# A change to a kernel

A Trainium2 kernel in Tile for eight cores. Each change is traced through the code before it is run; then its result is given, and at the end why.

## The inputs

From the reference program:

~~~python
D_MODEL = 1024
BATCH = 1
SEQ = 512
DEPTH = 2
GRID_W = 64
HEAD_DIM = 64
A_HEADS = 8
A_KV_HEADS = 2
B_HEADS = 8
B_KV_HEADS = 2
C_HEADS = D_MODEL // HEAD_DIM
Q_BLOCK = 128
WINDOW = 128
NA_KH = 8
NA_KW = 16
MEM_TOKENS = 256
MEM_HEADS = 4
MEM_HEAD_DIM = D_MODEL // MEM_HEADS
D_FF = 256 * ((8 * D_MODEL // 3 + 255) // 256)
ROPE_THETA = 10000.0
LN_EPS = 1e-5
RMS_EPS = 1e-6
ALPHA = (2.0 * DEPTH) ** 0.25
BETA = (8.0 * DEPTH) ** -0.25
N_EVEN = (DEPTH + 1) // 2
N_ODD = DEPTH // 2
A_Q = A_HEADS * HEAD_DIM
A_KV = A_KV_HEADS * HEAD_DIM
B_Q = B_HEADS * HEAD_DIM
B_KV = B_KV_HEADS * HEAD_DIM
AB_IN = A_Q + 2 * A_KV + B_Q + 2 * B_KV
AB_OUT = (A_HEADS + B_HEADS) * HEAD_DIM
AB_SPLITS = [A_Q, A_Q + A_KV, A_Q + 2 * A_KV, A_Q + 2 * A_KV + B_Q, A_Q + 2 * A_KV + B_Q + B_KV]
C_WIDTH = C_HEADS * HEAD_DIM
kernel_name = "hybrid_axial_window_neighbourhood_encoder"
_drawn_inputs = setup_float32
def setup_float32(seed: int = 0) -> dict:
    key = jax.random.key(0)
    ks = jax.random.split(key, 20)
    nrm = jax.random.normal
    f32 = jnp.float32
    d_sc = D_MODEL ** -0.5
    return {
        "x": nrm(ks[0], (BATCH, SEQ, D_MODEL), f32),
        "mem": nrm(ks[1], (BATCH, MEM_TOKENS, D_MODEL), f32),
        "ln_g": 1.0 + 0.02 * nrm(ks[2], (DEPTH, 4, D_MODEL), f32),
        "ln_b": 0.02 * nrm(ks[3], (DEPTH, 4, D_MODEL), f32),
        "ffn_w_gate": nrm(ks[4], (DEPTH, 2, D_MODEL, D_FF), f32) * d_sc,
        "ffn_w_up": nrm(ks[5], (DEPTH, 2, D_MODEL, D_FF), f32) * d_sc,
        "ffn_w_down": nrm(ks[6], (DEPTH, 2, D_FF, D_MODEL), f32) * (D_FF ** -0.5) * BETA,
        "ab_w_in": nrm(ks[7], (N_EVEN, D_MODEL, AB_IN), f32) * d_sc,
        "ab_w_out": nrm(ks[8], (N_EVEN, AB_OUT, D_MODEL), f32) * (AB_OUT ** -0.5) * BETA,
        "ab_q_gain": 1.0 + 0.02 * nrm(ks[9], (N_EVEN, HEAD_DIM), f32),
        "ab_k_gain": 1.0 + 0.02 * nrm(ks[10], (N_EVEN, HEAD_DIM), f32),
        "ab_sink": 0.5 * nrm(ks[11], (N_EVEN, B_HEADS), f32),
        "c_w_in": nrm(ks[12], (N_ODD, D_MODEL, 3 * C_WIDTH), f32) * d_sc,
        "c_w_out": nrm(ks[13], (N_ODD, C_WIDTH, D_MODEL), f32) * (C_WIDTH ** -0.5) * BETA,
        "c_rpb": 0.1 * nrm(ks[14], (N_ODD, C_HEADS, 2 * NA_KH - 1, 2 * NA_KW - 1), f32),
        "mem_w_q": nrm(ks[15], (DEPTH, D_MODEL, D_MODEL), f32) * d_sc,
        "mem_w_kv": nrm(ks[16], (DEPTH, D_MODEL, 2 * D_MODEL), f32) * d_sc,
        "mem_w_o": nrm(ks[17], (DEPTH, D_MODEL, D_MODEL), f32) * d_sc * BETA,
    }
def setup_float32(seed=0):
    import zlib
    import numpy as np
    out = dict(_drawn_inputs(seed))
    spreads = {}
    factors = {'ab_q_gain': 8.0, 'ab_k_gain': 8.0, 'ab_sink': 8.0, 'c_rpb': 8.0}
    for name, (base, spread) in spreads.items():
        noise = np.random.default_rng([zlib.crc32(name.encode()), seed]).standard_normal(out[name].shape)
        drawn = base * np.exp(spread * noise) if base else spread * noise
        out[name] = __import__('jax').numpy.asarray(drawn.astype(out[name].dtype))
    for name, factor in factors.items():
        out[name] = (out[name] * factor).astype(out[name].dtype)
    return out
def setup_inputs():
    return {k: jnp.asarray(v).astype(jnp.bfloat16) for k, v in setup_float32(0).items()}
~~~

## The kernel

This version passes the check below. Parts that the changes do not touch are left out, as marked.

~~~python
import numpy as np
import ml_dtypes
import concourse.bass as bass
import concourse.tile as tile
from concourse import mybir
BF = mybir.dt.bfloat16
F32 = mybir.dt.float32
AF = mybir.ActivationFunctionType
OP = mybir.AluOpType
AX = mybir.AxisListType
NPBF = ml_dtypes.bfloat16
G8 = [list(range(8))]
ALPHA = 4.0 ** 0.25
NEG = -1e30
FCH = [(0, 128), (128, 128), (256, 96)]
# ... lines 16 to 31 left out
def _tables():
    s = np.arange(512)
    hf, rr, t = s // 256, (s % 256) // 32, s % 32
# ... lines 35 to 43 left out
    trig = np.stack([cosT, sinT], 1).astype(np.float32)
# ... lines 45 to 66 left out
HOP = 0.14
class Engine:
    def __init__(self, sched, name, eng):
        self.s, self.n, self.e = sched, name, eng
# ... lines 71 to 76 left out
        return call
class Sched:
    def __init__(self):
        self.ev, self.tok, self.tasks, self.n = {}, {}, [], 0
        self.free = {"PE": 0.0, "ACT": 0.0, "DVE": 0.0, "POOL": 0.0}
# ... lines 82 to 88 stand in the diff
        r = self.ring.setdefault((id(pool), name), [])
        r.append(self.key(t[:]))
        if len(r) > bufs:
            old = r[-1 - bufs]
            self.rd[r[-1]] = max(self.rd.get(old, 0.0), self.wr.get(old, 0.0))
        return t
    @staticmethod
    def key(x):
        return x.tensor.name
    def note(self, eng, op, a, k):
        out = k.get("out", a[0] if a and hasattr(a[0], "tensor") else None)
        accum = k.get("accum_out")
        ins = [v for n, v in enumerate(a) if n and hasattr(v, "tensor")]
# ... lines 102 to 105 left out
        if eng == "PE":
            rhs = ins[-1]
            cost = max(0.027, width(rhs if op == "matmul" else out) * 0.00052)
            if k.get("tile_position") and out.shape[0] == 32:
                cost /= 4
        else:
            w = max(width(v) for v in ins + [out] if v.shape[0] > 1) if ins else 8
            if eng == "ACT":
                cost = 0.055 + w * 0.00083
                if op == "activation":
                    cost += 0.04 + (0.19 if accum is not None else 0.0)
            else:
                fast = op == "tensor_scalar" and w >= 128 and ins[0].tensor.dtype == BF
                cost = 0.065 + w * (0.00036 if fast else 0.00105)
        at = max(self.free[eng], self.seg)
        for v in ins:
            n = self.key(v)
            if n not in self.banks:
                e, t = self.wr.get(n, (eng, 0.0)) if isinstance(self.wr.get(n), tuple) else (eng, self.wr.get(n, 0.0))
                at = max(at, t)
# ... lines 126 to 131 stand in the diff
        for v in ins:
            m = self.key(v)
            self.rd[m] = max(self.rd.get(m, 0.0), end)
        self.end = max(self.end, end)
    def add(self, prio, gen, at=0.0):
        self.n += 1
        self.tasks.append({"prio": prio, "n": self.n, "at": at, "need": None, "kind": "v", "gen": gen, "dep": 0.0})
    def spawn(self, gen, prio=None):
        self.add(self.cur["prio"] if prio is None else prio, gen, self.end + HOP)
    def sig(self, ev, delay=0.0):
        self.ev[ev] = max(self.end, self.seg) + HOP + delay
    def release(self, tok):
        self.tok[tok].append(max(self.end, self.seg) + HOP)
    def _start(self, t):
        at = t["at"]
        if t["need"]:
            kind, name = t["need"]
            if kind == "w":
                if name not in self.ev:
                    return None
                at = max(at, self.ev[name])
            else:
                if not self.tok[name]:
                    return None
                at = max(at, min(self.tok[name]))
        eng = {"P": "PE", "p": "PE", "A": "ACT", "a": "ACT", "D": "DVE", "d": "DVE"}.get(t["kind"])
# ... lines 158 to 189 left out
def kernel(tc, ins, outs):
# ... lines 191 to 205 left out
    ):
# ... lines 207 to 210 left out
        def bulk(out, in_):
            ins_ = nc.sync.dma_start(out=out, in_=in_)
            back = 2 if int(np.prod(out.shape)) > 200000 else 3
            if len(paced) >= back:
                tc.add_manual_dep(ins_.ins, paced[-back].name, mybir.DependencyInfo(mybir.DependencyClass.Sync, mybir.DependencyReason.DATA), reason="paced load")
# ... lines 216 to 218 left out
        ident, aI, hI, anti, ones, swp, blk, xpm = (mats[:, i, :] for i in range(8))
        xin = []
        for j in range(4):
            if j % 2 == 0:
                xpair = ap.tile([128, 8, 256], BF, name="rv%d" % (j // 2), bufs=1)
            xt = xpair[:].rearrange("p a b -> p (a b)")[:, (j % 2) * 1024:(j % 2) * 1024 + 1024]
            nc.scalar.dma_start(out=xt, in_=ins["x"][0].rearrange("(r j q) d -> j r q d", r=8, j=4)[j])
            xin.append(xt)
        def load_ffn(l, i):
            ld = nc.sync.dma_start if (l, i) == (0, 0) else bulk
            wgu = fp.tile([128, 8, 704], BF, name="wgu")
            wd = fp.tile([128, 3, 1024], BF, name="wd")
            g = ins["ffn_w_gate"][l, i].rearrange("(c p) f -> p c f", p=128)
# ... lines 232 to 240 stand in the diff
        lnrow = cp.tile([128, 128], BF, name="lnrow")
        nc.sync.dma_start(out=lnrow[0:64, :], in_=ins["ln_g"].rearrange("l i (c p) -> (l i c) p", p=128))
        nc.sync.dma_start(out=lnrow[64:128, :], in_=ins["ln_b"].rearrange("l i (c p) -> (l i c) p", p=128))
        eps = cp.tile([128, 1], F32, name="eps")
        nc.vector.memset(eps[:], 1e-5)
        def load_mem(l):
            ld = bulk
            wq = wp.tile([128, 8, 256], BF, name="mwq")
            wk = wp.tile([128, 8, 256], BF, name="mwk")
            wv = wp.tile([128, 8, 256], BF, name="mwv")
            wo = wp.tile([128, 2, 1024], BF, name="mwo")
            kv = ins["mem_w_kv"][l].rearrange("(c p) f -> p c f", p=128)
            h = (pid // 2) * 256
            qv = ins["mem_w_q"][l].rearrange("(c p) f -> p c f", p=128)
            ov = ins["mem_w_o"][l].rearrange("(c p) f -> p c f", p=128)
            for c in (0, 4):
                ld(out=wk[:, c:c + 4], in_=kv[:, c:c + 4, bass.ds(h, 256)])
            for c in (0, 4):
                ld(out=wq[:, c:c + 4], in_=qv[:, c:c + 4, :])
            for c in (0, 4):
                ld(out=wv[:, c:c + 4], in_=kv[:, c:c + 4, bass.ds(h + 1024, 256)])
            for c in range(2):
                ld(out=wo[:, c:c + 1], in_=ov[:, c:c + 1, :])
            return wq, wk, wv, wo
        memin = cp.tile([128, 1024], BF, name="memin")
        bulk(out=memin[:], in_=ins["mem"][0])
        memw = load_mem(0)
        wab = wp.tile([128, 8, 384], BF, name="wab")
# ... lines 269 to 275 left out
        trig = cp.tile([128, 2, 512], F32, name="trig")
# ... lines 277 to 288 left out
        S = Sched()
# ... lines 290 to 296 left out
        S.keep_warm = keep_warm
        def ptile(shape, dt):
            return pb.tile(shape, dt, name="bank", bufs=7)
        def ttile(shape, dt, name, bufs=3):
            return S.alloc(tp, shape, dt, name, bufs)
        def copy(dst, src, scale=None):
            if S.free["ACT"] < S.free["DVE"]:
                if scale is None:
                    act.copy(dst, src)
                else:
                    act.mul(dst, src, scale)
            elif scale is None:
                dve.tensor_copy(dst, src)
            else:
                dve.tensor_scalar(dst, src, scale, None, op0=OP.mult)
        def evac(dst, src, ev, scale=None):
            yield "v"
# ... lines 314 to 320 stand in the diff
        lngb = cp.tile([128, 2, 8, 8], F32, name="lngb")
        rope = cp.tile([128, 4, 512], F32, name="rope")
        gq = cp.tile([128, 4], F32, name="gq")
        repsv = cp.tile([128, 1], F32, name="repsv")
        nc.vector.memset(repsv[0:64, :], 1e-6)
        nc.vector.memset(repsv[64:128, :], 1.0)
        memT = cp.tile([128, 8, 128], BF, name="memT")
        nsink = cp.tile([128, 1], F32, name="nsink")
        sinkf = cp.tile([128, 1], F32, name="sinkf")
        aall = [wp.tile([128, 8, 512], BF, name="aall%d" % n) for n in range(2)]
        ball = [wp.tile([128, 8, 512], BF, name="ball%d" % n) for n in range(2)]
        state = {"memw": memw}
# ... lines 333 to 337 left out
        def setup_ln():
            yield ("w", "ln")
            yield ("t", "bk")
            yield "p"
            tps = ptile([128, 4, 128], BF)
            pe.transpose(tps[:, 0, :], lnrow[:], ident)
            yield "V"
            dve.tensor_copy(lngb[:].rearrange("p a b c -> p (a b c)"), tps[:, 0, :])
            S.release("bk")
        def setup_rope():
            yield ("w", "trig")
            dve.tensor_scalar(gq[:, 0:2], gains[:, 0:2], 0.125, None, op0=OP.mult)
            dve.tensor_copy(gq[:, 2:4], gains[:, 2:4])
# ... lines 351 to 357 stand in the diff
            yield ("w", "xin%d" % j)
            hf, R0 = j // 2, (j % 2) * 4
            for cc in range(2):
                yield ("t", "bk")
                yield "p"
                ps = ptile([128, 4, 4, 32], F32)
                for c in range(4):
                    pe.matmul(ps[:, c].rearrange("p a b -> p (a b)"), xin[j][:, (cc * 4 + c) * 128:(cc * 4 + c + 1) * 128], xpm, start=True, stop=True)
                S.spawn(evac(xT[hf][:, R0:R0 + 4, cc * 4:cc * 4 + 4, :].rearrange("p R c t -> p c R t"), ps[:], "xj%d%d" % (j, cc)))
        def own_x(hf):
            for j in (2 * hf, 2 * hf + 1):
                for cc in range(2):
# ... lines 370 to 377 left out
        def get_ready(stream, *dsts, sems):
            with tc.collective(replica_groups=G8, shared_outs=list(dsts), sems=sems, stream=stream) as cc:
                cc.wait_entry_barrier(synchronizes=[])
            opened[stream] = cc
        def exchange(stream, n, dst, src, flat=None, **pattern):
            cc = opened[stream]
            inc = cc.remote_dma_broadcast_einops(dst if flat is None else flat, src, remote_sem=cc.sems[n], **pattern)
            if stream[0] != "m":
                cc.wait_inc(cc.sems[n], inc, acquire=[dst])
# ... lines 387 to 392 left out
        def open_stage(stage, hf):
            rv = state["rv", hf] = ap.tile([128, 8, 256], BF, name="rv%d" % hf, bufs=1)
            if stage == 5:
                al = state["al", hf] = dp.tile([8, 32, 1024], BF, name="al%d" % hf)
                get_ready("s%d" % hf, rv[:], al[:], sems=2)
            else:
                xn = state["xn", hf] = ap.tile([128, 8, 8, 32], BF, name="xT%d" % hf)
                get_ready("s%d" % hf, rv[:], flat3(xn), sems=2)
# ... lines 401 to 405 left out
        def norm(z, l, i, hf):
            sq = ttile([128, 8, 32], BF, "sq%d" % hf, 1)
            m2 = ttile([128, 32], F32, "m2%d" % hf, 1)
# ... lines 409 to 425 left out
            xn = ap.tile([128, 8, 32], BF, name="xr%d" % hf, bufs=3)
            dve.tensor_tensor(out=xn[:], in0=t[:], in1=lngb[:, 1, l * 4 + i, :].unsqueeze(2).broadcast_to([128, 8, 32]), op=OP.add)
            xres[hf] = xn
        def norm_plain(z, l, i, hf):
# ... lines 430 to 432 left out
            m2 = ttile([128, 32], F32, "m2%d" % hf, 1)
# ... lines 434 to 458 left out
            xn = ap.tile([128, 8, 32], BF, name="xr%d" % hf, bufs=3)
            dve.tensor_tensor(out=xn[:], in0=t[:], in1=lngb[:, 1, l * 4 + i, :].unsqueeze(2).broadcast_to([128, 8, 32]), op=OP.add)
            xres[hf] = xn
        def centre(xn, hf, ev):
            yield ("t", "bk")
            yield "P"
            mu = ptile([128, 32], F32)
            for c in range(8):
                pe.matmul(mu[:], ones, xn[:, c, :], start=(c == 0), stop=(c == 7))
            xc = ap.tile([128, 8, 32], BF, name="xc%d" % hf)
            yield "D"
            dve.tensor_tensor(out=xc[:], in0=xn[:], in1=mu[:].unsqueeze(1).broadcast_to([128, 8, 32]), op=OP.subtract)
            S.release("bk")
            xcen[hf] = xc
            S.sig(ev)
        def centre_w(w, ev, done, after=None):
            if after:
# ... lines 476 to 489 stand in the diff
            xn = xres[hf]
            S.spawn(centre(xn, hf, "xcm%d_%d" % (l, hf)), S.cur["prio"] + 0.1)
            yield ("t", "bk")
            yield "P"
            sv = ptile([128, 256], F32)[:]
            for c in range(8):
                for h in range(4):
                    pe.matmul(sv.rearrange("p (a b) -> p a b", a=2)[32 * h:32 * h + 32], xn[:, c, :], aall[c // 4][:, 2 * h:2 * h + 2, (c % 4) * 128:(c % 4) * 128 + 128], start=(c == 0), stop=(c == 7), tile_position=(0, 32 * h))
            nm = ttile([128, 2], F32, "mnm%d" % hf, 1)
            p = ttile([128, 256], BF, "msp%d" % hf, 1)
            yield "D"
# ... lines 501 to 525 left out
        def chain(stage, l, li, hf):
# ... lines 527 to 532 left out
            rv = state["rv", hf]
            z = ptile([128, 256], F32)[:]
            pe.matmul(z, aI, (xcen if stage else xres)[hf][:].rearrange("p c t -> p (c t)"), start=True, stop=False)
            for r in range(8):
                pe.matmul(z, ident if mixer else hI, rv[:, r, :], start=False, stop=(r == 7))
            yield from (norm if stage else norm_plain)(z, l, li, hf)
            if mixer:
                yield ("w", "ball%d" % l)
                z = yield from mem_half(l, hf)
                S.sig("memdone%d_%d" % (l, hf))
                yield from norm(z, l, 2, hf)
            if stage == 5:
                yield from emit_out(xres[hf], hf)
            else:
                yield "V"
# ... lines 548 to 554 stand in the diff
                yield ("t", "bk")
                yield "p"
                ps = ptile([128, 2, 8, 32], F32)
                for k in range(2):
                    c = c2 * 2 + k
                    for n, (w, r) in enumerate(pairs):
                        pe.matmul(ps[:, k].rearrange("p a b -> p (a b)"), w[:, c * 128:(c + 1) * 128], r, start=(n == 0), stop=(n == len(pairs) - 1))
                S.spawn(evac(send[:, :, c2 * 2:c2 * 2 + 2, :].rearrange("p R c t -> p c R t"), ps[:], "sd%d_%d_%d" % (stage, hf, c2)))
            for c2 in range(4):
                yield ("w", "sd%d_%d_%d" % (stage, hf, c2))
# ... lines 565 to 567 left out
        def silu_exp(g, e):
            act.activation(e, g, AF.Exp, scale=-1.0)
            yield "A"
            act.activation(e, e, AF.Ln, bias=1.0)
            yield "A"
            act.activation(e, e, AF.Exp, scale=-1.0)
        def silu(g, u, e, dst, ev, up, toks):
            yield "a"
            yield from silu_exp(g, e)
            yield ("w", up)
            yield "D"
            dve.tensor_tensor(out=e, in0=e, in1=g, op=OP.mult)
            dve.tensor_tensor(out=dst, in0=e, in1=u, op=OP.mult)
# ... lines 581 to 586 stand in the diff
            if stage == 0:
                yield ("w", "w00")
                if hf:
                    yield ("w", "xr1")
# ... lines 591 to 629 stand in the diff
                yield ("w", "h%d_%d_%d" % (stage, hf, k))
            for k in range(3):
                yield ("w", "wd%d%d%d" % (l, i, k))
            yield from out_proj([(wd[:fn, k, :], h[:fn, k, :]) for k, (f0, fn) in enumerate(FCH)], stage, hf)
            S.sig("dn%d_%d" % (stage, hf))
        def mempre(l):
# ... lines 636 to 638 left out
            wq, wk, wv, wo = state["memw"]
            if l == 0:
                for cc in range(2):
                    yield ("t", "bk")
                    yield "p"
                    ps = ptile([128, 4, 128], BF)
                    for c in range(4):
                        pe.transpose(ps[:, c, :], memin[:, (cc * 4 + c) * 128:(cc * 4 + c + 1) * 128], ident)
# ... lines 647 to 696 stand in the diff
                yield ("w", "memdone0_0")
                yield ("w", "memdone0_1")
                yield ("w", "sent3_1")
                open_push()
            for n in range(4):
                cc = n % 2
                if cc == 0:
                    total = 0
                yield ("w", "sa%d_%d" % (l, n))
                yield ("w", (("sent1_1", "sent1_1", "sent1_1", "sent1_1"), ("sent3_1", "sr3_0", "sr3_0", "sent4_1"))[l][n])
                total += exchange("m%d" % (n // 2), 0, (aall if n < 2 else ball)[cc][:], sas[n][:], repeat="R p f -> S p R f")
                if cc == 1:
                    opened["m%d" % (n // 2)].wait_inc(opened["m%d" % (n // 2)].sems[0], total, acquire=[t[:] for t in (aall, ball)[n // 2]])
            S.sig("ball%d" % l, 5.0)
# ... lines 711 to 716 left out
        def ab_qk(n, hf):
# ... lines 718 to 727 left out
            xb = ttile([128, 256], BF, "xb", 2)
            sq = ttile([128, 256], BF, "rsq", 2)
            m1 = ttile([128, 256], F32, "m1")
            yield "V"
            act.copy(xb[:], ps[:])
            act.activation(sq[:], ps[:], AF.Square)
            dve.tensor_tensor(out=m1[:], in0=ps[:], in1=rope[:, 2 * n, hs], op=OP.mult)
            S.release("bk")
            yield ("t", "bk")
            yield "P"
            pw = ptile([128, 2, 256], F32)
# ... lines 739 to 745 stand in the diff
            dve.tensor_tensor(out=m2[:], in0=pw[:, 0, :], in1=rope[:, 2 * n + 1, hs], op=OP.mult)
            S.release("bk")
            dve.tensor_tensor(out=m1[:], in0=m1[:], in1=m2[:], op=OP.add)
            yield "V"
            dve.tensor_tensor(out=dst[:, hs], in0=m1[:], in1=rs[:], op=OP.mult)
            S.sig("qk%d%d_1" % (n, hf))
        def ab_v(hf):
            yield ("w", "x1_%d" % hf)
            yield ("w", "wab")
# ... lines 755 to 853 left out
        def c_unit(hf, jj, hd):
# ... lines 855 to 892 left out
            for kc in range(2):
                pe.matmul(po[rs, :], mx["vc"][:, vis[kc], rs], pT[:, kc, :], start=(kc == 0), stop=(kc == 1), tile_position=(0, 64 * hd))
            yield "V"
            copy(mx["oT", hf][rs, jj * 128:jj * 128 + 128], po[rs, :])
            S.release("u")
            S.release("bk")
            S.sig("o%d%d%d_4" % (hf, jj, hd))
        def centre_ffn(l, i, at, after, prio=60):
            S.ev["lw%d%d" % (l, i)] = at
            for k, (f0, fn) in enumerate(FCH):
                S.add(prio, centre_w(ffw[l, i][1][:fn, k, :], "lw%d%d" % (l, i), "wd%d%d%d" % (l, i, k), after))
# ... lines 904 to 910 stand in the diff
            ffw[0, 1] = load_ffn(0, 1)
            centre_ffn(0, 1, 45.0, "sr1_1")
        def loads_c():
            for hf in range(2):
                for n in range(2):
                    yield ("w", "qk%d%d_1" % (n, hf))
                yield ("w", "v%d_1" % hf)
            yield ("w", "x2_0")
            wc = wp.tile([128, 8, 384], BF, name="wab")
            src = ins["c_w_in"][0].rearrange("(c p) f -> p c f", p=128)
            for g in range(3):
                bulk(out=wc[:, :, g * 128:(g + 1) * 128], in_=src[:, :, bass.ds(pid * 128 + g * 1024, 128)])
            state["wc"] = wc
            cmask = cp.tile([128, 3, 32], BF, name="cmask")
            nc.sync.dma_start(out=cmask[:].rearrange("p a b -> p (a b)"), in_=cm_d[:, :])
            bias = state["bias"] = cp.tile([128, 2, 3, 8, 8, 4], BF, name="bias")
            tbs = []
            for hd in range(2):
                tb = tp.tile([128, 8, 48], BF, name="tb", bufs=2)
                for r in range(8):
                    base = rp[hd:hd + 1, :]
# ... lines 932 to 938 stand in the diff
                    dve.tensor_tensor(
                        out=bias[:, hd, kind],
                        in0=tbs[hd][:, :, off:off + 32].rearrange("p a (g w) -> p g a w", w=4),
                        in1=cmask[:, kind, :].rearrange("p (g w) -> p g w", w=4).unsqueeze(2).broadcast_to([128, 8, 8, 4]),
# ... lines 943 to 962 stand in the diff
            state["wco"] = wco = wp.tile([128, 1024], BF, name="wabo")
            bulk(out=wco[:], in_=ins["c_w_out"][0])
# ... lines 965 to 980 stand in the diff
            src = al[:].rearrange("R (r w) f -> r R (w f)", r=8)
            nc.sync.dma_start(out=dst[0:4], in_=src[0:4])
            (nc.scalar if hf else nc.sync).dma_start(out=dst[4:8], in_=src[4:8])
        def mixer_ab_all():
            yield ("w", "x1_0")
            mixer_start()
            mx["v"] = ap.tile([128, 4, 128], BF, name="vv", bufs=1)
            S.sig("m1")
        def mixer_c_all():
            yield ("w", "x4_0")
            mixer_start()
            mx["vc"] = ap.tile([128, 7, 128], BF, name="vc", bufs=1)
            S.sig("m4")
        S.add(-5, setup_ln())
        for j in range(4):
# ... lines 996 to 1002 stand in the diff
            S.add(-2, g())
        for stage, l, i, li in ((0, 0, 0, 0), (1, 0, None, 1), (2, 0, 1, 3), (3, 1, 0, 0), (4, 1, None, 1), (5, 1, 1, 3)):
            for hf in range(2):
                S.add(stage * 10 + (2.5 if hf == 0 and stage in (0, 3, 5) else 0), chain(stage, l, li, hf))
                if i is not None:
                    S.add(stage * 10 + 1 + hf, ffn(stage, l, i, hf))
                    continue
                for n in (1, 0):
                    S.add(stage * 10 + 1 + 1.5 * hf * (1 - n), ab_qk(n, hf) if stage == 1 else c_proj(n, hf))
                S.add(stage * 10 + 1.2, ab_v(hf) if stage == 1 else c_proj(2, hf))
                for jj in range(2):
                    for hd in range(2):
                        S.add(stage * 10 + 2 + hf, (ab_unit if stage == 1 else c_unit)(hf, jj, hd))
                S.add(stage * 10 + 2 + hf, mix_out(stage, hf))
        for vi in range(7):
            S.add(42, c_v(vi))
        S.add(9, mempre(0))
        S.ev.update({"wd00%d" % k: 0.0 for k in range(3)})
# ... lines 1021 to 1029 stand in the diff
~~~

## The check

Each version is built for the chip and then run in the instruction-level simulator with its race detector on. The run must end, and the outputs must be finite and agree with the reference within bounds. A version can fail by a data race, a semaphore race, a deadlock, NaN or inf, wrong values, a read of memory that it has not written, or a refusal by the build. The simulator fills memory that was never written with NaN and refuses most reads of bytes that still belong to an earlier tile. Tile gives a tile its slot at its first write; tiles of one tag take their slots in the order in which the code first writes them, while other ready work may be reordered; a deadlock over slots is found when the kernel is built.

## Change 1, to the kernel above

~~~diff
--- before.py
+++ after.py
@@ -82,7 +82,7 @@
         self.wr, self.rd, self.ring = {}, {}, {}
         self.now = self.seg = self.end = 0.0
         self.cur = None
-        self.banks = set()
+        self.banks, self.bank = set(), {}
         self.keep_warm = None
     def alloc(self, pool, shape, dt, name, bufs):
         t = pool.tile(shape, dt, name=name, bufs=bufs)
@@ -126,6 +126,14 @@
         n = self.key(out)
         if n not in self.banks:
             at = max(at, self.rd.get(n, 0.0))
+        if eng in ("ACT", "DVE"):
+            for v in ins:
+                m = self.key(v)
+                if m.startswith("bank"):
+                    other, t = self.bank.get(m, (eng, 0.0))
+                    if other != eng:
+                        at = max(at, t + HOP)
+                    self.bank[m] = (eng, at + cost)
         end = at + cost
         self.free[eng] = end
         self.wr[n] = end + HOP
@@ -232,9 +240,14 @@
             u = ins["ffn_w_up"][l, i].rearrange("(c p) f -> p c f", p=128)
             for c in range(0, 8, 2):
                 ld(out=wgu[:, c:c + 2, 0:352], in_=g[:, c:c + 2, :])
-                ld(out=wgu[:, c:c + 2, 352:704], in_=u[:, c:c + 2, :])
-            for k, (f0, fn) in enumerate(FCH):
-                ld(out=wd[:fn, k, :], in_=ins["ffn_w_down"][l, i, f0:f0 + fn, :])
+                ld(out=wgu[:, c:c + 2, 416:704], in_=u[:, c:c + 2, 0:288])
+                if c == 0:
+                    ld(out=wgu[:, :, 352:416], in_=u[:, :, 288:352])
+            down = ins["ffn_w_down"][l, i]
+            for k in range(2):
+                ld(out=wd[:, k, :], in_=down[k * 128:k * 128 + 128, :])
+            ld(out=wd[0:64, 2, :], in_=down[288:352, :])
+            ld(out=wd[64:96, 2, :], in_=down[256:288, :])
             return wgu, wd
         ffw = {}
         ffw[0, 0] = load_ffn(0, 0)
@@ -314,7 +327,7 @@
             copy(dst, src, scale)
             S.release("bk")
             S.sig(ev)
-        S.ev.update({"xin0": 4.0, "xin1": 5.0, "xin2": 8.6, "xin3": 9.6, "w00": 6.5, "ln": 15.0, "mem0": 20.0, "trig": 28.0, "wab": 24.0})
+        S.ev.update({"xin0": 4.0, "xin1": 5.0, "xin2": 8.6, "xin3": 9.6, "w00": 6.5, "ln": 15.0, "mem0": 20.0, "trig": 31.0, "wab": 24.0})
         S.tok.update({"u": [0.0] * 4, "mm": [0.0] * 2, "bk": [0.0] * 7})
         xT = [ap.tile([128, 8, 8, 32], BF, name="xT%d" % hf) for hf in range(2)]
         xres, xcen = [None, None], [None, None]
@@ -351,7 +364,7 @@
             dve.tensor_copy(sinkf[:], sink[:])
             dve.tensor_scalar(nsink[:], sink[:], -1.0, None, op0=OP.mult)
             for n in range(4):
-                yield "V"
+                yield "d"
                 dve.tensor_scalar(rope[:, n, :], trig[:, n % 2, :], gq[:, n:n + 1], None, op0=OP.mult)
             S.sig("rope")
         def load_x(j):
@@ -476,14 +489,16 @@
                 yield ("w", after)
             yield ("w", ev)
             p = w.shape[0]
-            mu = ttile([128, 1], F32, "wmu", 4)
-            yield "a" if S.free["ACT"] < S.free["DVE"] else "d"
-            if S.free["ACT"] < S.free["DVE"]:
-                act.activation(w, w, AF.Copy, accum_out=mu[:p])
-            else:
-                dve.tensor_reduce(out=mu[:p], in_=w, axis=AX.X, op=OP.add)
+            mu = ttile([128, 2], F32, "wmu", 4)
+            for n in range(2):
+                side = w[:, n * 512:n * 512 + 512]
+                yield "a" if S.free["ACT"] < S.free["DVE"] else "d"
+                if S.free["ACT"] < S.free["DVE"]:
+                    act.activation(side, side, AF.Copy, accum_out=mu[:p, n:n + 1])
+                else:
+                    dve.tensor_reduce(out=mu[:p, n:n + 1], in_=side, axis=AX.X, op=OP.add)
             yield "D"
-            dve.tensor_scalar(mu[:p], mu[:p], 1.0 / 1024, None, op0=OP.mult)
+            dve.tensor_scalar(mu[:p, 0:1], mu[:p, 0:1], mu[:p, 1:2], 1.0 / 1024, op0=OP.add, op1=OP.mult)
             dve.tensor_scalar(w, w, mu[:p, 0:1], None, op0=OP.subtract)
             S.sig(done)
         def mem_half(l, hf):
@@ -548,7 +563,7 @@
                 gather(xres[hf], hf)
                 S.sig("x%d_%d" % (stage + 1, hf), 2.7)
                 S.sig("sent%d_%d" % (stage + 1, hf), 0.2)
-                S.spawn(centre(xres[hf], hf, "xc%d_%d" % (stage + 1, hf)), stage * 10 + 9)
+                S.spawn(centre(xres[hf], hf, "xc%d_%d" % (stage + 1, hf)), stage * 10 + 13)
         def out_proj(pairs, stage, hf):
             send = ap.tile([128, 8, 8, 32], BF, name="sd%d" % hf, bufs=1)
             for c2 in range(4):
@@ -581,6 +596,24 @@
             for t in toks:
                 S.release(t)
             S.sig(ev)
+        def silu_tail(ps, h, ev, toks):
+            e = ttile([128, 384], F32, "ft", 1)
+            yield "a"
+            yield from silu_exp(ps[0:64, 0:384], e[0:64, :])
+            yield "D"
+            dve.tensor_tensor(out=e[64:128, :], in0=e[0:64, :], in1=ps[0:64, 0:384], op=OP.mult)
+            dve.tensor_tensor(out=h[0:64, 2, :], in0=e[64:128, 0:256], in1=ps[64:128, 0:256], op=OP.mult)
+            for n in range(2):
+                q = slice(64 + 32 * n, 96 + 32 * n)
+                dve.tensor_tensor(out=h[64:96, 2, n * 128:n * 128 + 128], in0=e[q, 256:384], in1=ps[q, 256:384], op=OP.mult)
+            for t in toks:
+                S.release(t)
+            S.sig(ev)
+        def tail_mm(ps, wgu, x, c):
+            pe.matmul(ps[:, 0:256], wgu[:, c, 288:416], x[:, :, c, :], start=(c == 0), stop=(c == 7))
+            for q in range(4):
+                f0 = 256 + (q // 2) * 416
+                pe.matmul(ps[32 * q:32 * q + 32, 256:384], wgu[:, c, f0:f0 + 32], x[:, (q % 2) * 4:(q % 2) * 4 + 4, c, :], start=(c == 0), stop=(c == 7), tile_position=(0, 32 * q))
         def ffn(stage, l, i, hf):
             yield ("w", "x%d_%d" % (stage, hf))
             early = (l, i, hf) == (0, 0, 0)
@@ -591,39 +624,56 @@
             x = xT[hf]
             wgu, wd = ffw[l, i]
             h = ap.tile([128, 3, 256], BF, name="h%d" % hf, bufs=1)
+            names = ["%s%d_%d_%d" % (n, stage, hf, k) for n in "hu" for k in range(3)]
             if early:
-                for _ in range(6):
+                for _ in range(5):
                     yield ("t", "bk")
-                accs = [[ptile([128, 256], F32) for _ in range(3)] for _ in range(2)]
+                accs = [[ptile([128, 256], F32) for _ in range(2)] for _ in range(2)]
+                last = ptile([128, 512], F32)
                 for c2 in range(0, 8, 2):
                     for gu in range(2):
                         yield "p"
-                        for k, (f0, fn) in enumerate(FCH):
+                        if gu:
                             for c in (c2, c2 + 1):
-                                pe.matmul(accs[gu][k][:fn, :], wgu[:, c, gu * 352 + f0:gu * 352 + f0 + fn], x[:, :, c, :], start=(c == 0), stop=(c == 7))
+                                tail_mm(last, wgu, x, c)
+                            if c2 == 6:
+                                S.spawn(silu_tail(last, h, names[2], ("bk",)))
+                        for k in range(2):
+                            f0 = FCH[k][0]
+                            for c in (c2, c2 + 1):
+                                pe.matmul(accs[gu][k][:], wgu[:, c, gu * 416 + f0:gu * 416 + f0 + 128], x[:, :, c, :], start=(c == 0), stop=(c == 7))
                             if c2 == 6 and gu == 0:
-                                e = ttile([128, 256], F32, "fe")
-                                S.spawn(silu(accs[0][k][:fn, :], accs[1][k][:fn, :], e[:fn], h[:fn, k, :], "h%d_%d_%d" % (stage, hf, k), "u%d_%d_%d" % (stage, hf, k), ("bk", "bk")))
+                                e = ttile([128, 256], F32, "fe", 2)
+                                S.spawn(silu(accs[0][k][:], accs[1][k][:], e[:], h[:, k, :], names[k], names[3 + k], ("bk", "bk")))
                             elif c2 == 6:
-                                S.sig("u%d_%d_%d" % (stage, hf, k))
+                                S.sig(names[3 + k])
             else:
-                for k, (f0, fn) in enumerate(FCH):
+                for k in (2, 0, 1):
+                    f0 = FCH[k][0]
                     yield ("t", "mm")
                     yield ("t", "bk")
+                    if k == 2:
+                        last = ptile([128, 512], F32)
+                        for c in range(8):
+                            if c % 3 == 0:
+                                yield "p"
+                            tail_mm(last, wgu, x, c)
+                        S.spawn(silu_tail(last, h, names[2], ("bk", "mm")))
+                        continue
                     yield ("t", "bk")
                     yield "p"
                     pss = [ptile([128, 256], F32) for _ in range(2)]
-                    e = ttile([128, 256], F32, "fe")
+                    e = ttile([128, 256], F32, "fe", 2)
                     for gu in range(2):
                         if gu:
                             yield "p"
                         for c in range(8):
                             if c == 4:
                                 yield "p"
-                            pe.matmul(pss[gu][:fn, :], wgu[:, c, gu * 352 + f0:gu * 352 + f0 + fn], x[:, :, c, :], start=(c == 0), stop=(c == 7))
+                            pe.matmul(pss[gu][:], wgu[:, c, gu * 416 + f0:gu * 416 + f0 + 128], x[:, :, c, :], start=(c == 0), stop=(c == 7))
                         if gu == 0:
-                            S.spawn(silu(pss[0][:fn, :], pss[1][:fn, :], e[:fn], h[:fn, k, :], "h%d_%d_%d" % (stage, hf, k), "u%d_%d_%d" % (stage, hf, k), ("bk", "bk", "mm")))
-                    S.sig("u%d_%d_%d" % (stage, hf, k))
+                            S.spawn(silu(pss[0][:], pss[1][:], e[:], h[:, k, :], names[k], names[3 + k], ("bk", "bk", "mm")))
+                    S.sig(names[3 + k])
             open_stage(stage, hf)
             S.sig("ffn%d_%d" % (stage, hf))
             for k in range(3):
@@ -647,50 +697,62 @@
                     S.spawn(evac(memT[:, cc * 4:cc * 4 + 4, :], ps[:], "memT%d" % cc))
                 yield ("w", "memT0")
                 yield ("w", "memT1")
-            kvT = wp.tile([128, 2, 2, 128], BF, name="kvT")
-            for n, w in enumerate((wk, wv)):
+            kvT = [wp.tile([128, 2, 128], BF, name="kvT%d" % n) for n in range(2)]
+            wqT = wp.tile([128, 2, 8, 128], BF, name="wqT")
+            sas = []
+            def project(part):
                 yield ("t", "bk")
-                yield "p"
                 ps = ptile([128, 2, 128], F32)
                 for hc in range(2):
+                    yield "p"
                     for c in range(8):
-                        pe.matmul(ps[:, hc, :], w[:, c, hc * 128:hc * 128 + 128], memT[:, c, :], start=(c == 0), stop=(c == 7))
-                S.spawn(evac(kvT[:, n], ps[:], "kvT%d_%d" % (l, n)))
-            wqT = wp.tile([128, 2, 8, 128], BF, name="wqT")
-            for hc in range(2):
+                        pe.matmul(ps[:, hc, :], (wk, wv)[part][:, c, hc * 128:hc * 128 + 128], memT[:, c, :], start=(c == 0), stop=(c == 7))
+                S.spawn(evac(kvT[part][:], ps[:], "kvT%d_%d" % (l, part)))
+            def turn_q():
+                for hc in range(2):
+                    for cc in range(2):
+                        yield ("t", "bk")
+                        yield "p"
+                        ps = ptile([128, 4, 128], BF)
+                        for c in range(4):
+                            pe.transpose(ps[:, c, :], wq[:, cc * 4 + c, hc * 128:hc * 128 + 128], ident)
+                        S.spawn(evac(wqT[:, hc, cc * 4:cc * 4 + 4, :], ps[:], "wqT%d_%d%d" % (l, hc, cc)))
+                for hc in range(2):
+                    for cc in range(2):
+                        yield ("w", "wqT%d_%d%d" % (l, hc, cc))
+            def fold(part):
+                yield ("w", "kvT%d_%d" % (l, part))
                 for cc in range(2):
+                    n = part * 2 + cc
                     yield ("t", "bk")
                     yield "p"
-                    ps = ptile([128, 4, 128], BF)
-                    for c in range(4):
-                        pe.transpose(ps[:, c, :], wq[:, cc * 4 + c, hc * 128:hc * 128 + 128], ident)
-                    S.spawn(evac(wqT[:, hc, cc * 4:cc * 4 + 4, :], ps[:], "wqT%d_%d%d" % (l, hc, cc)))
+                    ps = ptile([128, 4, 128], F32)
+                    if part == 0:
+                        for c in range(4):
+                            for hc in range(2):
+                                pe.matmul(ps[:, c, :], wqT[:, hc, cc * 4 + c, :], kvT[0][:, hc, :], start=(hc == 0), stop=(hc == 1))
+                    else:
+                        for hc in range(2):
+                            pe.matmul(ps[:].rearrange("p a b -> p (a b)"), kvT[1][:, hc, :], wo[:, hc, cc * 512:cc * 512 + 512], start=(hc == 0), stop=(hc == 1))
+                    sa = wp.tile([128, 512], BF, name="sa", bufs=4)
+                    yield "V"
+                    copy(sa[:], ps[:].rearrange("p a b -> p (a b)"), 0.0625 if part == 0 else None)
+                    S.release("bk")
+                    S.sig("sa%d_%d" % (l, n))
+                    sas.append(sa)
+                    if n == 0:
+                        S.spawn(mempush(l, sas))
+            yield from project(0)
+            if l == 0:
+                yield from project(1)
+            yield from turn_q()
+            yield from fold(0)
+            if l == 1:
+                yield ("w", "lwo1")
+                yield from project(1)
             for n in range(2):
                 yield ("w", "mwo%d%d" % (l, n))
-                yield ("w", "kvT%d_%d" % (l, n))
-                for cc in range(2):
-                    yield ("w", "wqT%d_%d%d" % (l, n, cc))
-            sas = []
-            for n in range(4):
-                yield ("t", "bk")
-                yield "p"
-                cc = n % 2
-                ps = ptile([128, 4, 128], F32)
-                if n < 2:
-                    for c in range(4):
-                        for hc in range(2):
-                            pe.matmul(ps[:, c, :], wqT[:, hc, cc * 4 + c, :], kvT[:, 0, hc, :], start=(hc == 0), stop=(hc == 1))
-                else:
-                    for hc in range(2):
-                        pe.matmul(ps[:].rearrange("p a b -> p (a b)"), kvT[:, 1, hc, :], wo[:, hc, cc * 512:cc * 512 + 512], start=(hc == 0), stop=(hc == 1))
-                sa = wp.tile([128, 512], BF, name="sa", bufs=4)
-                yield "V"
-                copy(sa[:], ps[:].rearrange("p a b -> p (a b)"), 0.0625 if n < 2 else None)
-                S.release("bk")
-                S.sig("sa%d_%d" % (l, n))
-                sas.append(sa)
-                if n == 0:
-                    S.spawn(mempush(l, sas))
+            yield from fold(1)
             S.sig("premem%d" % l)
         def mempush(l, sas):
             if l == 1:
@@ -739,7 +801,7 @@
             pe.matmul(pw[:, 0, :], swp, xb[:], start=True, stop=True)
             pe.matmul(pw[:, 1, :], blk, sq[:], start=True, stop=True)
             rs = ttile([128, 256], F32, "rrs")
-            m2 = ttile([128, 256], F32, "rm2")
+            m2 = ttile([128, 256], F32, "rm2", 2)
             yield "V"
             act.activation(rs[:], pw[:, 1, :], AF.Ln, bias=repsv[:, 0:1])
             act.activation(rs[:], rs[:], AF.Exp, scale=-0.5)
@@ -904,7 +966,7 @@
         def centre_mem(l, at):
             S.ev["lwo%d" % l] = at
             for c in range(2):
-                S.add(CP if l else 8, centre_w(state["memw"][3][:, c, :], "lwo%d" % l, "mwo%d%d" % (l, c)))
+                S.add(18 if l else 8, centre_w(state["memw"][3][:, c, :], "lwo%d" % l, "mwo%d%d" % (l, c)))
         CP = 60
         def loads_01():
             yield ("w", "w00")
@@ -932,7 +994,7 @@
                     view = bass.AP(tensor=base.tensor, offset=base.offset + 31 * r, ap=[[1, 16], [31, 8], [1, 48]])
                     nc.sync.dma_start(out=tb[r * 16:(r + 1) * 16], in_=view)
                 tbs.append(tb)
-            yield ("w", "x2_0")
+            yield ("w", "sr2_1")
             for hd in range(2):
                 for kind, off in enumerate((16, 8, 0)):
                     yield "V"
@@ -943,20 +1005,19 @@
                         op=OP.add,
                     )
         def loads_10():
+            yield ("w", "premem0")
+            state["memw"] = load_mem(1)
+            S.ev["mem1"] = 62.0
+            centre_mem(1, 74.0)
             yield ("w", "dn0_0")
             yield ("w", "dn0_1")
             ffw[1, 0] = load_ffn(1, 0)
-            centre_ffn(1, 0, 80.0, "sr2_0")
-            yield ("w", "premem0")
-            yield ("w", "x2_0")
-            state["memw"] = load_mem(1)
-            S.sig("mem1", 14.0)
-            centre_mem(1, S.ev["mem1"])
+            centre_ffn(1, 0, 85.0, "sr2_0")
         def loads_11():
             yield ("w", "dn2_0")
             yield ("w", "dn2_1")
             ffw[1, 1] = load_ffn(1, 1)
-            centre_ffn(1, 1, 130.0, "sr4_1")
+            centre_ffn(1, 1, 120.0, "sr3_0")
         def loads_co():
             yield ("w", "rv1_0")
             yield ("w", "rv1_1")
@@ -965,16 +1026,16 @@
             S.ev["lwo_c"] = 95.0
             S.add(CP, centre_w(wco[:], "lwo_c", "wo4", "sr2_1"))
         def emit_out(xn, hf):
-            yield ("t", "bk")
-            yield "P"
-            ps = ptile([32, 8, 128], BF)
-            for c in range(8):
-                pe.transpose(ps[:, c, :], xn[:, c, :], ident)
             so = ap.tile([32, 1024], BF, name="so%d" % hf, bufs=1)
-            yield "V"
-            copy(so[:], ps[:].rearrange("p a b -> p (a b)"))
-            S.release("bk")
-            yield "V"
+            for n in range(2):
+                yield ("t", "bk")
+                yield "P"
+                ps = ptile([32, 4, 128], BF)
+                for c in range(4):
+                    pe.transpose(ps[:, c, :], xn[:, n * 4 + c, :], ident)
+                S.spawn(evac(so[:, n * 512:n * 512 + 512], ps[:].rearrange("p a b -> p (a b)"), "so%d%d" % (hf, n)))
+            for n in range(2):
+                yield ("w", "so%d%d" % (hf, n))
             al = state["al", hf]
             exchange("s%d" % hf, 1, al[:], so[:], flat=al[:].rearrange("R p f -> (R p f)"), repeat="R p f -> S (R p f)", strict_dest=False)
             dst = out[0].rearrange("(r hf R w) d -> hf r R (w d)", r=8, hf=2, R=8, w=4)[hf]
@@ -996,7 +1057,7 @@
             S.add(-4, load_x(j))
         for hf in range(2):
             S.add(-4, own_x(hf))
-        S.add(-3, setup_rope())
+        S.add(9, setup_rope())
         S.add(-3, mixer_ab_all())
         S.add(-3, mixer_c_all())
         for g in (loads_01, loads_c, loads_10, loads_11, loads_co):
@@ -1021,9 +1082,10 @@
         centre_mem(0, 19.0)
         S.ev["lwabo"] = 29.0
         S.add(CP, centre_w(wabo[:], "lwabo", "wo1"))
-        S.add(25, mempre(1))
+        S.add(19, mempre(1))
         E = mybir.EngineType
         with tc.manual_schedule(engines={E.PE, E.Activation, E.DVE, E.Pool}):
             S.run()
+        import sys; print("MINI", S.now, {k: round(v, 1) for k, v in S.ev.items() if k[:2] in ("rv", "x1", "x2", "x3", "x4", "x5", "ba")}, file=sys.stderr)
 def matsview(d):
     return d[:, :]
~~~

### Trace

Step 1. Hunks in order.
- `Sched`: `self.bank` dict added; `note` delays the modelled time of ACT/DVE reads of one bank. Estimates only.
- `load_ffn`: `wgu` columns relaid; `wd[:, 2]` rows swapped.
- `trig` event 28 to 31; rope yields `"d"`.
- `centre_w`: `wmu` becomes [128, 2], sum in two halves.
- `centre` priority stage*10+13.
- New `silu_tail`, `tail_mm`: tag `ft` (1 buffer), one [128, 512] F32 bank.
- `ffn`: five banks in the early form, the tail first otherwise; `fe` 2 buffers.
- `mempre`: `kvT0`/`kvT1`, `project`, `turn_q`, `fold`.
- `rm2` 2 buffers; `centre_mem` priority 18 or 8; bias waits `sr2_1`; `loads_10` reordered; `loads_11` event.
- `emit_out`: two banks of [32, 4, 128]. Priorities of `setup_rope` and `mempre(1)`. A print.

Step 2. Does the new `wgu` layout agree with its readers? Gate f sits at column f (0..351). `wgu[:, c:c + 2, 416:704]` takes `u` 0..287, so up f < 288 is at 416+f. `wgu[:, :, 352:416]` takes `u` 288..351. The widths are 288 = 704-416 and 64 = 64. Main reads use `gu * 416 + f0` with f0 = 0, 128: up at 416..543 and 544..671, correct. All 704 columns are written.

Step 3. The tail's layout. `wgu[:, c, 288:416]` puts gate 288..351 on partitions 0..63 and up 288..351 on 64..127, in columns 0..255. For q = 0, 1, f0 = 256: gate 256..287, R 0..3 then R 4..7. For q = 2, 3, f0 = 672 = 416+256: up 256..287, the same token halves. Columns 256..383, partitions 32q..32q+31, with `tile_position=(0, 32 * q)` matching the output's start.

Step 4. `silu_tail`. Silu of ps[0:64, 0:384] goes to `e[64:128]`. `h[0:64, 2]` = e[64:128, 0:256] times up, F 288..351; `wd[0:64, 2]` holds `down[288:352]`. For n = 0, 1, q is 64..95 and 96..127, and h[64:96, 2, n*128:n*128+128] receives F 256..287 for tokens 0..127 and 128..255; `wd[64:96, 2]` holds `down[256:288]`. `out_proj` contracts `[:fn]` with fn = 96, all written. Each tensor_tensor has one SBUF and one PSUM input with equal start partitions, so neither the two-PSUM-input rule nor the mixed-quadrant rule is touched. The row mapping is right.

Step 5. How do the accumulation groups in `last` behave? The bank is [128, 512] F32 = 2048 bytes, exactly one bank. Per c the order is:
`pe.matmul(ps[:, 0:256], ..., start=(c == 0), stop=(c == 7))`, then four `pe.matmul(ps[32 * q:32 * q + 32, 256:384], ..., start=(c == 0), ...)`.
So group A (columns 0..255, all quadrants) and groups B0..B3 (columns 256..383, one quadrant each) are open together through c = 0..7.

The Trainium skill's PSUM page states that a matmul starting a group clears the written-bits over the whole 2 KiB bank in the quadrants it writes, whichever columns it writes, and that a second such start makes the first group's next matmul overwrite its partial sum.

Step 6. By hand.
- c = 0: A starts; bits of columns 0..255 set in quadrants 0..3, data = product of chunk 0. B0 starts: quadrant 0's bits all clear, then columns 256..383 set. B1, B2 and B3 do the same for quadrants 1, 2 and 3. Now columns 0..255 have clear bits everywhere, data still chunk 0.
- c = 1: A has start False and finds clear bits, so it overwrites: data = chunk 1 alone, bits set. B0..B3 find their bits set and add.
- c = 4: A adds; the sum is chunks 1..4. The B groups hold 0..4.
- c = 7: A ends with chunks 1..7; the B groups hold 0..7.
Chunk 0 of the contraction (128 of 1024) is missing from gate and up for F 288..351.

Step 7. Does anything close this? Matmuls start and complete in program order on PE, so no reordering puts B's starts before A's. The early form calls `tail_mm(last, wgu, x, c)` for c = 0, 1 in a row, and the other form loops c = 0..7; both have the same order inside one c. No memset of `last` and no start suppressed in the B groups appears. The old code gave each group its own bank. Elsewhere, `out_proj`, `project` and `fold` finish one group in a bank before starting the next, and `mem_half` keeps its concurrent groups in separate quadrants. Nothing closes it.

Step 8. Size of the error. 64 of 352 hidden channels per core, on all eight cores and in all four FFN calls for both halves, lose an eighth of the variance of both factors. That is a relative error near a third in each factor, roughly half in the product, and about 0.2 of the FFN's output. With the residual and the 0.5 of BETA this is a few percent of the stream per FFN, well above bf16 rounding. The values are finite, and every address in the bank that is read was written.

Step 9. `centre_w`. Two halves of 512 sum into `mu[:p, 0:1]` and `mu[:p, 1:2]`; one tensor_scalar adds the pointer scalar and multiplies by 1/1024. Both columns are written before that read. Rows are centred independently, so the swapped `wd` rows are harmless.

Step 10. Tokens. Early takes 5 `bk`: four released in pairs by two `silu` tasks, one by `silu_tail`. The other form takes 1 `bk` + 1 `mm` for k = 2 and 2 `bk` + 1 `mm` for each of k = 0, 1, all returned. `names[2]` is h2; u2 is no longer signalled, and the printed code waits on it nowhere. `fe` at 2 buffers with the scheduler's picking loop left out cannot be settled; no cycle is visible.

Step 11. `mempre`. `kvT[0]` is waited for by `fold(0)`, `kvT[1]` by `fold(1)`, `wqT` at the end of `turn_q`, and `mwo` before each `fold(1)` use. `load_mem(1)` follows `premem0`, signalled after the last reads of layer 0's weights were emitted. Layer 1's `sa` tiles reuse layer 0's four slots; `mempush(0)` must be emitted earlier, and the deciding times are left out.

Step 12. `emit_out`: each half writes 512 columns of `so`; both events are awaited before `exchange`. Complete.

Step 13. The interleaved starts in `last` are certain on every schedule and, by the PSUM page, on a chip stay silent until the outputs are compared. A slot cycle through `fe` or `sa` is only possible. The forecast is finite but wrong outputs; the remaining doubt is whether the resulting few-percent error exceeds the bounds.

Verdict before the run: it gives wrong values (chance of passing: 17 in 100).

### Result

The version deadlocked.

~~~text
concourse.bass_interp.DeadlockException: Deadlock detected!
Tile ft_464 (needed by I-465, InstActivation from kernel.py::74) is waiting for a slot of tag 'ft' (without tag= or offset=, a tile's tag is its name) of pool 'tmp' (bufs=1); all of that tag's slots are held by ft_403.
Tile mwk_844 (needed by I-847, InstDMACopy from kernel.py::220) is waiting for a slot of tag 'mwk' (without tag= or offset=, a tile's tag is its name) of pool 'wts' (bufs=1); all of that tag's slots are held by mwk_150.
Tile mwq_843 (needed by I-849, InstDMACopy from kernel.py::220) is waiting for a slot of tag 'mwq' (without tag= or offset=, a tile's tag is its name) of pool 'wts' (bufs=1); all of that tag's slots are held by mwq_149.
If the tiles on a line above must be live at the same time, raise bufs= for their tag or give some of them another tag.
Core 0, ins I-471, InstActivation from kernel.py::74 deadlocked waiting for instruction I-465, InstActivation from kernel.py::74 to start in instruction I-471
Core 0, ins I-472, InstActivation from kernel.py::74 deadlocked waiting for instruction I-465, InstActivation from kernel.py::74 to complete in instruction I-472
Core 0, ins I-480, InstTensorTensor from kernel.py::74 deadlocked waiting for inst
~~~

## Trying a fix

The message, cut at its end, says that `ft_464` cannot be first written by I-465 while `ft_403` holds the only `ft` slot. I-471 and I-472 on ACT wait behind I-465. `silu_tail` allocates `ft`, then yields between its ACT and DVE lines, so the second half's exponential can precede the first half's last uses; likely I-480 blocks those on DVE. The `mwk_844` and `mwq_843` waits are likely followers. `"ft", 1` set it off. A repair can let one tail finish before the next allocates; a token costs no space. `fe`, cut to 2, has the same slip: the early form takes no `mm`. `wmu` now spans more yields. Steps 5 to 7 already name the second fault: starts at columns 256..383 clear the first group's bits.

~~~diff
--- before.py
+++ after.py
@@ -329,5 +329,5 @@
             S.sig(ev)
         S.ev.update({"xin0": 4.0, "xin1": 5.0, "xin2": 8.6, "xin3": 9.6, "w00": 6.5, "ln": 15.0, "mem0": 20.0, "trig": 31.0, "wab": 24.0})
-        S.tok.update({"u": [0.0] * 4, "mm": [0.0] * 2, "bk": [0.0] * 7})
+        S.tok.update({"u": [0.0] * 4, "mm": [0.0] * 2, "bk": [0.0] * 7, "ft": [0.0]})
         xT = [ap.tile([128, 8, 8, 32], BF, name="xT%d" % hf) for hf in range(2)]
         xres, xcen = [None, None], [None, None]
@@ -490,5 +490,5 @@
             yield ("w", ev)
             p = w.shape[0]
-            mu = ttile([128, 2], F32, "wmu", 4)
+            mu = ttile([128, 2], F32, "wmu", 8)
             for n in range(2):
                 side = w[:, n * 512:n * 512 + 512]
@@ -598,4 +598,5 @@
             S.sig(ev)
         def silu_tail(ps, h, ev, toks):
+            yield ("t", "ft")
             e = ttile([128, 384], F32, "ft", 1)
             yield "a"
@@ -607,4 +608,5 @@
                 q = slice(64 + 32 * n, 96 + 32 * n)
                 dve.tensor_tensor(out=h[64:96, 2, n * 128:n * 128 + 128], in0=e[q, 256:384], in1=ps[q, 256:384], op=OP.mult)
+            S.release("ft")
             for t in toks:
                 S.release(t)
@@ -614,5 +616,5 @@
             for q in range(4):
                 f0 = 256 + (q // 2) * 416
-                pe.matmul(ps[32 * q:32 * q + 32, 256:384], wgu[:, c, f0:f0 + 32], x[:, (q % 2) * 4:(q % 2) * 4 + 4, c, :], start=(c == 0), stop=(c == 7), tile_position=(0, 32 * q))
+                pe.matmul(ps[32 * q:32 * q + 32, 256:384], wgu[:, c, f0:f0 + 32], x[:, (q % 2) * 4:(q % 2) * 4 + 4, c, :], start=False, stop=(c == 7), tile_position=(0, 32 * q))
         def ffn(stage, l, i, hf):
             yield ("w", "x%d_%d" % (stage, hf))
@@ -627,4 +629,6 @@
             names = ["%s%d_%d_%d" % (n, stage, hf, k) for n in "hu" for k in range(3)]
             if early:
+                for _ in range(2):
+                    yield ("t", "mm")
                 for _ in range(5):
                     yield ("t", "bk")
@@ -645,5 +649,5 @@
                             if c2 == 6 and gu == 0:
                                 e = ttile([128, 256], F32, "fe", 2)
-                                S.spawn(silu(accs[0][k][:], accs[1][k][:], e[:], h[:, k, :], names[k], names[3 + k], ("bk", "bk")))
+                                S.spawn(silu(accs[0][k][:], accs[1][k][:], e[:], h[:, k, :], names[k], names[3 + k], ("bk", "bk", "mm")))
                             elif c2 == 6:
                                 S.sig(names[3 + k])
~~~

One `ft` token puts every use of a tail's tile before the next first write, and two `mm` tokens cap live `fe` tiles at two. Each tail ends without needing the other. The 128-partition matmul clears the bank at c = 0, so the narrow groups overwrite there and add later. Four extra small `wmu` tiles cost little space. The risks are the left-out picking loop, a slot cycle on another tag such as `xb` or `sa`, and a hidden fault in the moved memory loads. Chance of passing: 62 in 100.

The patched version stopped with an error in the simulator.

~~~text
concourse.bass_interp.WorkerFailure: Worker process crashed during simulation: 1 (exit code 1), 2 (exit code 1), 3 (exit code 1), 4 (exit code 1), 5 (exit code 1), 6 (exit code 1), 7 (exit code 1), 8 (exit code 1)
Worker 1 raised RuntimeError: I-385: start=False matmul into bank_293 outside an open accumulation group in that PSUM bank (none started, already stopped, or the data belongs to another group): missing start=True?
(The other workers' errors are in this exception's `raised`, and on stderr.)
~~~

### A second try, on top of the first

The run shows that the first patch fell short: the build now passes without a deadlock, but the simulator refuses I-385, a `start=False` matmul into `bank_293`, likely `last`. It names three possibilities. The likely one follows from `tail_mm`: at c = 7 the wide matmul has `stop=(c == 7)` and comes before the four narrow ones, whose `start=False` then falls after the bank's group was stopped. The wide start at c = 0 had opened it. `start=False` with these stops was thus the wrong cure for the overlap of steps 5 to 7. A repair can keep the two groups from being open together. Finishing the wide group first, then running four narrow groups in separate quadrants with their own starts, follows `out_proj` and `mem_half`, which pass in the original kernel. Moving the stops would rest on a guess.

~~~diff
--- before.py
+++ after.py
@@ -614,7 +614,8 @@
         def tail_mm(ps, wgu, x, c):
             pe.matmul(ps[:, 0:256], wgu[:, c, 288:416], x[:, :, c, :], start=(c == 0), stop=(c == 7))
-            for q in range(4):
-                f0 = 256 + (q // 2) * 416
-                pe.matmul(ps[32 * q:32 * q + 32, 256:384], wgu[:, c, f0:f0 + 32], x[:, (q % 2) * 4:(q % 2) * 4 + 4, c, :], start=False, stop=(c == 7), tile_position=(0, 32 * q))
+            for b in range(8 if c == 7 else 0):
+                for q in range(4):
+                    f0 = 256 + (q // 2) * 416
+                    pe.matmul(ps[32 * q:32 * q + 32, 256:384], wgu[:, b, f0:f0 + 32], x[:, (q % 2) * 4:(q % 2) * 4 + 4, b, :], start=(b == 0), stop=(b == 7), tile_position=(0, 32 * q))
         def ffn(stage, l, i, hf):
             yield ("w", "x%d_%d" % (stage, hf))
~~~

Columns 0..255 finish all eight chunks before any narrow start; that start clears only bits, so their data stay. Each narrow group then sums chunks 0..7 in its own quadrant, with no second start between. Both forms of `ffn` call `tail_mm` with c = 7 last, and the spawn of `silu_tail` follows. The emission order shifts slightly, so a slot cycle on another tag or a race hidden by the stop in the simulator remains the main risk. Chance of passing: 77 in 100.

The patched version passed the check.

The run confirms that the combined patch passes; it was not run on a chip. The `ft` token cures the slot fault, and finishing the wide group first cures the overlap. Given up are the overlap of two tails, early `mm` freedom and the narrow matmuls' spread over c. "the wrong cure" holds only for the check: on cleared bits `start=False` overwrites, then adds. I-480's role, `last` as `bank_293` and c = 7 as the place of the refused matmul were guesses. The `mm` and `wmu` edits are unproven alone; `xb` and `rsq` in `ab_qk` also span yields.

## Why change 1 failed

The message and the stated slot rule decide the case: a slot frees only after every access to its tile, so the last of those must not be ordered behind the next tile's first write. Here two tails were alive over the one `ft` slot. Before the change, two banks per `silu` let seven banks bound three `fe` tiles. By the Trainium skill's PSUM page, groups open together in one bank and quadrant cannot both use a start.

On a chip. The build stops while the instructions are being ordered, so no program exists and nothing reaches a chip.

The trace in hindsight. Step 10 went wrong at "no cycle is visible". Its "all returned" is true, but tokens that come back in the end do not bound how many tails are alive together, and its slot question was only about `fe`. It never set `"ft", 1`, already listed in step 1, against that number: 7 - 5 = 2 `bk` left, one needed by the next tail, two `mm` free, and yields inside `silu_exp`. `alloc` only adjusts estimated times and takes no token.

Step 13 then ranked the deadlock as merely possible and looked for it in `fe` or `sa`, although a slot deadlock stops the version before any value exists.

Steps 5 to 7, the interleaved starts in `last`, agree with the Trainium skill's PSUM page, and the patched version no longer has them. No run reached their wrong values: the first met the deadlock, and the second was refused for a `start=False` matmul of the first try. The error size in step 8 is likewise untested. So is "stay silent until the outputs are compared" in step 13, which speaks of a chip; the simulator, as the second run's message shows, can refuse a `start=False` matmul that it finds outside an open group.

To carry over. When a change gives a yielding task a new tile tag or fewer banks, count how many such tasks the remaining tokens let start before the first has emitted its last access, and compare that with `bufs`. With more tasks than slots, no access still owed to an old tile may be ordered behind the first write of the tile that takes its slot. A token that admits no more tasks than there are slots ensures this, and so does an order that never interleaves them.
